# A change to a kernel

A Trainium2 kernel in raw Bass. Each change is traced through the code before it is run; then its result is given, and at the end why.

## The inputs

From the reference program:

~~~python
D_MODEL = 1024
BATCH = 1
SEQ = 128
DEPTH = 2
DEC_BATCH = 1
DEC_SEQ = 512
PAST_LEN = 128
GRID_W = 64
HEAD_DIM = 64
GQA_HEADS = 8
GQA_KV_HEADS = 2
GQA_GROUP = GQA_HEADS // GQA_KV_HEADS
GLA_HEADS = 4
GLA_DK = 64
GLA_DV = 128
GLA_RANK = 16
GLA_TAU = 16.0
GLA_CHUNK = 64
DIFF_HEADS = 4
DIFF_DV = 2 * HEAD_DIM
N_BRANCH = 3
BRANCH_W = 512
FFN_HIDDEN = ((8 * D_MODEL + 3 * 256 - 1) // (3 * 256)) * 256
ROPE_THETA = 10000.0
Q_BLOCK = 128
EPS = 1e-6
SPLIT_SIZES = (
    GQA_HEADS * HEAD_DIM, GQA_KV_HEADS * HEAD_DIM, GQA_KV_HEADS * HEAD_DIM,
    GLA_HEADS * GLA_DK, GLA_HEADS * GLA_DK, GLA_HEADS * GLA_DV, 2 * GLA_RANK, GLA_HEADS * GLA_DV,
    DIFF_HEADS * 2 * HEAD_DIM, DIFF_HEADS * 2 * HEAD_DIM, DIFF_HEADS * DIFF_DV,
    N_BRANCH * D_MODEL,
)
N_IN = sum(SPLIT_SIZES)
kernel_name = 'hybrid_diffusion_gqa_gla_diffattn_step'
~~~

The reference program's inputs, by name, type and shape:

~~~text
x_prompt: float32 [1, 128, 1024]
x_sample: float32 [1, 512, 1024]
c: float32 [1, 1024]
cache_gqa_k: float32 [1, 2, 128, 2, 64]
cache_gqa_v: float32 [1, 2, 128, 2, 64]
state_gla: float32 [1, 2, 2, 4, 64, 128]
cache_diff_k: float32 [1, 2, 128, 4, 2, 64]
cache_diff_v: float32 [1, 2, 128, 4, 128]
c_ctx: float32 [1024]
w_mod: float32 [2, 1024, 6144]
b_mod: float32 [2, 6144]
norm1: float32 [2, 1024]
norm2: float32 [2, 1024]
w_in: float32 [2, 1024, 6944]
gqa_q_norm: float32 [2, 64]
gqa_k_norm: float32 [2, 64]
gla_alpha_up: float32 [2, 2, 16, 256]
gla_alpha_bias: float32 [2, 2, 256]
gla_out_norm: float32 [2, 128]
diff_q_norm: float32 [2, 64]
diff_k_norm: float32 [2, 64]
diff_lambda: float32 [2, 4, 64]
diff_sub_norm: float32 [2, 128]
w_branch: float32 [2, 3, 512, 1024]
w_out: float32 [2, 1024, 1024]
w_ffn_in: float32 [2, 1024, 5632]
w_ffn_out: float32 [2, 2816, 1024]
~~~

## The kernel

This version passes the check below. Parts that the changes do not touch are left out, as marked.

~~~python
import math
from contextlib import ExitStack, contextmanager
import numpy as np
import concourse.bass as bass
from concourse import mybir
F32 = mybir.dt.float32
F32R = mybir.dt.float32r
I32 = mybir.dt.int32
ACT = mybir.ActivationFunctionType
ALU = mybir.AluOpType
AX = mybir.AxisListType
ds = bass.ds
P = 128
D = 1024
KT = D // P
DEPTH = 2
SEQ, DEC, PAST = 128, 512, 128
TT = (SEQ + DEC) // P
# ... lines 19 to 24 stand in the diff
RANK = 16
TAU = 16.0
CH = 64
NCH = T // CH
# ... lines 29 to 32 left out
W256 = 256
# ... lines 34 to 36 left out
K_ID, K_ONE, K_LAM = 0, 128, 258
# ... lines 38 to 44 left out
        self.sem, self.base, self.local = sem, 0, 0
    def step(self, ins, by=1):
        ins.then_inc(self.sem, by)
        self.local += by
        return self.sem, self.base + self.local
# ... lines 50 to 65 left out
    step = buf.ap[-1][0]
# ... lines 67 to 73 left out
class Stages:
    def __init__(self, nc, ctx):
        self.nc, self.ctx, self.sems = nc, ctx, {}
        at = self.at
# ... lines 78 to 85 left out
        def place(name, shape):
            t = at(name, shape, small[0])
            small[0] += -(-4 * int(np.prod(shape[1:])) // 32) * 32
            return t
        self.cst = place("cst", [P, K_COLS])
# ... lines 91 to 93 left out
        self.mod = place("mod", [P, 48, 2])
        self.aff = place("aff", [P, 2, KT, 2])
        self.nw = place("nw", [P, DEPTH, 2, KT])
        self.nlam = place("nlam", [P, DEPTH, 4])
# ... lines 98 to 100 left out
        self.sml = place("sml", [P, 160])
# ... lines 102 to 106 left out
        self.mrow = at("mrow", [P, 4, 512], 77824 + 8192)
# ... lines 108 to 138 left out
        self.g_sq = place("g_sq", [P, 2, P])
        self.rq = at("rq", [P, 8, TT, P], x1)
        self.glr = at("glr", [P, TT, BW], x1 + 20480)
        self.kv = at("kv", [P, 11, TT + 1, P], x0)
        a = x0 + 33792
        self.r_sq = at("r_sq", [P, 2 * T], a)
        self.r_t = at("r_t", [P, 2 * T], a + 5120)
        self.r_c = at("r_c", [P, 4, TT, HD], a + 10240)
# ... lines 147 to 157 stand in the diff
        self.gate = at("gate", [P, 2, T], x1 + 20480)
        self.gy = at("gy", [P, 2, T], x1 + 25600)
        n = x1 + 10240
        self.n_x = at("n_x", [P, 4, T], n)
        self.n_sq = at("n_sq", [P, 3, T], n + 10240)
        self.n_st = place("n_st", [P, 16])
        self.gH = at("gH", [P, 12, T], x0, F32R)
        self.gL = at("gL", [P, 12, T], x0 + 30720, F32R)
# ... lines 166 to 168 left out
        self.ps = ctx.enter_context(nc.psum_tensor("ps", [P, 8, 512], F32))
    def at(self, name, shape, offset, dt=F32):
        return self.nc.alloc_sbuf_tensor_at(name, shape, dt, offset=16512 + offset)
    def sem(self, name):
        if name not in self.sems:
            self.sems[name] = self.ctx.enter_context(self.nc.semaphore(name))
        return self.sems[name]
# ... lines 176 to 184 left out
def halves(ap):
    return ap.rearrange("p (h c) -> p h c", h=2)
def high_part(nc, m, act, slot, loaded, used=None):
# ... lines 188 to 207 left out
def next_low(engine, m, eng, nxt, to=None):
# ... lines 209 to 211 left out
def took_loads(sp, m, by=16):
    for slot in range(2):
# ... lines 214 to 216 left out
def load_out(sp, m, w, L, s, k0, nk, cols, slot, sem):
    src = w[ds(L, 1), k0 * P:(k0 + nk) * P, ds(s * cols, cols)].rearrange("a (k p) c -> p (a k) c", p=P)
# ... lines 219 to 231 left out
def transposed_tile(nc, m, slot, col, cols, nk, aH, aL, k0, pair, ks=None):
# ... lines 233 to 253 left out
def mod_slab(nc, pe, m, s, loaded, bank, at=None):
    pe.wait_ge(m.sem(f"mod_loaded{s % 4}"), 16 * loaded)
    return mod_groups(nc, m, m.modw[s % 4], bank, (s % 2) * W256 if at is None else at)
# ... lines 257 to 264 left out
def turn_mod(nc, m, n, bank, at=0):
    for t in range(n):
        last = nc.tensor.matmul(m.ps[:, bank, at + 2 * t:at + 2 * t + 2], m.mrow[:, t // 4, (t % 4) * P:(t % 4 + 1) * P],
                                m.sel[:, :], start=True, stop=True)
    return last
def add_mod_bias(nc, m, L, bank, t, n, at=0):
# ... lines 271 to 273 left out
def affine(nc, m, dve, order, L, n):
    first = (8, 32)[n]
    done = order.step(nc.vector.tensor_scalar(m.aff[:, n, :, :], m.mod[:, first:first + KT, :], 1.0, None, ALU.add))
# ... lines 277 to 281 left out
        last = nc.tensor.matmul(m.ps[:, bank + col // 512, col % 512:col % 512 + P],
                                m.n_st[:, 5 + n:6 + n].broadcast_to([P, P]), m.cst[:, K_ID:K_ID + P],
                                start=True, stop=True)
# ... lines 285 to 287 left out
        ins = engine.tensor_scalar(seg, seg, m.aff[:, which, k, c:c + 1], m.mod[:, (0, 24)[which] + k, c:c + 1],
                                   ALU.mult, ALU.add)
    return ins
def gla(nc, m, d, L, nxt):
    units = [(hp, dr) for hp in range(2) for dr in range(2)]
    def ds_at(idx, rows=slice(0, P)):
        tt, half = idx // 2, idx % 2
# ... lines 295 to 301 left out
                        sp.wait_ge(m.sem("slab_used"), 4 * u - 3 + j)
                    load_mod(sp, m, d, L, 8 + 4 * u + j)
                if u:
                    sp.wait_ge(m.sem("o_done"), 5 * u)
# ... lines 306 to 348 left out
                act.wait_ge(m.sem("slab_used"), 4 * u + 4)
# ... lines 350 to 379 left out
                    mod_slab(nc, pe, m, j, u + 1, 4 + j // 2).then_inc(m.sem("slab_used"), 1)
# ... lines 381 to 385 left out
                def scores(tt):
                    a = 5 * u + tt
                    if a >= 1:
                        pe.wait_ge(m.sem("a_masked"), a)
                    for hh in range(2):
                        h = slice(64 * hh, 64 * hh + 64)
                        last = nc.tensor.matmul(m.ps[:, 6 + hh, 0:P], tok(m.g_ki[h, :], tt),
                                                tok(m.g_qd[h, :], tt), start=True, stop=True)
                    last.then_inc(m.sem("a_done"), 1)
# ... lines 395 to 398 left out
                    pe.wait_ge(m.sem("mod_copied"), u)
# ... lines 400 to 422 left out
                    last.then_inc(m.sem("o_done"), 1)
                mod_slab(nc, pe, m, 3, u + 1, 5).then_inc(m.sem("slab_used"), 1)
# ... lines 425 to 436 left out
            def inverse(hp):
                return order.step(nc.vector.reciprocal(m.g_st[:, 40 + 10 * hp:50 + 10 * hp],
                                                       m.g_st[:, 20 + 10 * hp:30 + 10 * hp]))
# ... lines 440 to 477 left out
                    dve.wait_ge(m.sem("o_done"), 5 * u)
# ... lines 479 to 508 left out
                        dve.wait_ge(m.sem("o_done"), a - 1)
# ... lines 510 to 515 left out
                add_mod_bias(nc, m, L, 2, 16 + 8 * u, 8).then_inc(m.sem("mod_copied"), 1)
# ... lines 517 to 530 left out
                    dve.wait_ge(m.sem("o_done"), a + 1)
# ... lines 532 to 538 left out
            dve.wait_ge(m.sem("mod_copied"), 4)
# ... lines 540 to 546 left out
def project_attention(nc, m, d, L):
# ... lines 548 to 550 left out
    def place(s):
        if s < 4:
            return m.rq[:, 2 * s:2 * s + 2, :, :]
        b = {4: 8, 5: 0, 6: 2, 7: 4, 8: 6}[s]
        return m.kv[:, b:b + 2, 0:TT, :]
# ... lines 556 to 564 left out
    with m.block() as block:
# ... lines 566 to 595 left out
        def _(act):
# ... lines 597 to 608 left out
            def high(s):
# ... lines 610 to 612 left out
            for s in range(n):
# ... lines 614 to 622 left out
                            act.wait_ge(m.sem("turned"), turn + 1)
# ... lines 624 to 630 left out
                if s in normed:
# ... lines 632 to 637 left out
                                         ).then_inc(m.sem("squares"), 1)
# ... lines 639 to 641 left out
                    nc.scalar.activation(m.r_st[:, 1, 0:10 * nb], m.r_st[:, 0, 0:10 * nb], ACT.Sqrt, scale=1.0 / HD,
                                         bias=m.cst[:, K_LAM + 4:K_LAM + 5]).then_inc(m.sem("head_std"), 1)
                    q += 1
        @block.vector
        def _(dve):
# ... lines 647 to 649 left out
            for s, (_, kind) in enumerate(slabs):
# ... lines 651 to 656 left out
                dve.wait_ge(m.sem("squares"), q + 1)
# ... lines 658 to 664 left out
                marks = []
# ... lines 666 to 682 left out
                for b in range(nb):
                    xb = x[:, b, :, :].rearrange("p t (g u f) -> p (t g) u f", u=2, f=16)
                    tb = m.r_t[:, b * T:(b + 1) * T].rearrange("p (g u f) -> p g u f", u=2, f=16)[:, :, ::-1, :]
                    ins = nc.vector.tensor_tensor(xb, xb, tb, ALU.add)
                    if s == 4 or b == 0:
                        done = order.step(ins)
                if s == 4:
                    dve.wait_ge(*done)
                    for h in range(2):
                        ins = nc.vector.tensor_copy(m.kv[:, 10, 0:TT, (1 - h) * HD:(2 - h) * HD],
# ... lines 693 to 697 left out
        def _(pe):
            turn = 0
            for s in range(n):
                pe.wait_ge(m.sem("low_ready"), s + 1)
                for tt in range(TT):
# ... lines 703 to 706 left out
                    for after, buf, b, tiles, _ in turns[s]:
                        if after == tt:
                            pe.wait_ge(m.sem("normed"), s - 1)
                            if tiles > TT:
                                pe.wait_ge(m.sem("caches"), 6 * 16)
# ... lines 712 to 745 stand in the diff
            if more:
                for j in range(8):
                    if j >= 4:
                        sp.wait_ge(m.sem("slab_used"), j - 3)
                    load_mod(sp, m, d, L + 1, j)
            for j in range(2):
                next_load(sp, m, nxt, j, *(("slab_used", 8) if more else ()))
# ... lines 753 to 970 stand in the diff
                dve.wait_ge(*done)
                order.step(affine(nc, m, dve, order, L + 1, 0))
def merge(nc, m, d, L, nxt):
    rows = [m.rq[:, b, :, :] for b in range(4)] + \
           [m.glr[:, :, b * P:(b + 1) * P] for b in range(4)] + [m.rq[:, 4 + b, :, :] for b in range(4)]
    pairs = KT // 2
    with m.block() as block:
        @block.sync
        def _(sp):
            took_loads(sp, m)
            def loads(dp, first=0):
                for i in range(first, 3):
                    for kind in range(2):
                        sp.wait_ge(m.sem("low_ready"), dp * 6 + 2 * i + kind + 1)
                        load_merge(sp, m, d, L, dp, i, kind, m.sem(f"slab_loaded{kind}"))
# ... lines 986 to 992 left out
        def _(act):
            act.sem_inc(m.sem("gates_ready"), 2)
            act.sem_inc(m.sem("high_ready"), 1)
            nc.scalar.activation(m.sml[:, 20:40], m.sml[:, 0:20], ACT.Sqrt, scale=1.0 / P,
                                 bias=m.cst[:, K_LAM + 4:K_LAM + 5]).then_inc(m.sem("o_std"), 1)
            def high(dp, s):
                slot = s % 2
                act.wait_ge(m.sem(f"slab_loaded{slot}"), dp * 48 + 16 * (s // 2 + 1))
                act.wait_ge(m.sem("tile_done"), dp * 12 + 2 * s + 2)
# ... lines 1002 to 1008 stand in the diff
                if t == 8:
                    high(0, 1)
            def split(ks):
                for k in ks:
                    act.wait_ge(m.sem("mixed"), 4 * (k // 2 + 1))
                    nc.scalar.activation(m.hH[:, k, :], m.mix[:, k, :], ACT.Copy).then_inc(m.sem("mix_high"), 1)
            def round_(dp, first, last):
# ... lines 1016 to 1034 left out
        def _(dve):
            order = Signal(m.sem("dve_order"))
            dve.sem_inc(m.sem("low_ready"), 3)
            dve.sem_inc(m.sem("gated"), 2)
# ... lines 1039 to 1041 left out
            def low(dp, s):
                slot = s % 2
                n = SLAB if slot == 0 else 1024
                dve.wait_ge(m.sem("high_ready"), dp * 6 + s + 1)
                nc.vector.tensor_tensor(m.wL[:, slot, 0:n], m.raw[:, slot, 0:n], m.wH[:, slot, 0:n].bitcast(F32),
                                        ALU.subtract).then_inc(m.sem("low_ready"), 1)
# ... lines 1048 to 1055 stand in the diff
                    nc.vector.tensor_tensor(o, o, inv, ALU.mult).then_inc(m.sem("o_normed"), 1)
                if t == 8:
                    low(0, 1)
            def split(ks):
# ... lines 1060 to 1063 left out
            def round_(dp, first, last):
                for i in range(3):
# ... lines 1066 to 1072 left out
                    for c in range(2):
# ... lines 1074 to 1077 left out
                        nc.vector.tensor_tensor(halves(y), halves(m.gate[:, c, :]), m.ps[:, 4 + 2 * c:6 + 2 * c, 0:HALF],
                                                ALU.mult).then_inc(m.sem("gated"), 1)
                        dve.wait_ge(m.sem("gated"), dp * 6 + 2 * i + c + 1 + 2)
                        if i:
                            nc.vector.tensor_tensor(mix, mix, y, ALU.add).then_inc(m.sem("mixed"), 1)
                            dve.wait_ge(m.sem("mixed"), dp * 4 + 2 * i + c - 1)
            round_(0, True, False)
            for dp in range(1, pairs - 1):
                round_(dp, False, False)
            round_(pairs - 1, False, True)
            split((6, 7))
        @block.tensor
# ... lines 1090 to 1097 stand in the diff
                b = 2 * (2 + t % 2)
                for tt in range(CTX):
                    c = (tt % 2) * P + CH * (tt // 2)
                    nc.tensor.transpose(m.ps[:, b + tt // 2, c:c + P], rows[t][:, tt, :], m.cst[:, K_ID:K_ID + P])
                for h in range(2):
                    r = slice(CH * h, CH * h + CH)
                    c = 256 * (1 - h)
# ... lines 1105 to 1111 stand in the diff
            pe.wait_ge(m.sem("turned_low"), 12)
            def round_(dp, first):
                for i in range(3):
                    if not (first and i == 0):
                        pe.wait_ge(m.sem("low_ready"), dp * 6 + 2 * i + 3)
                        for c in range(2):
                            pe.wait_ge(m.sem("gates_ready"), dp * 6 + 2 * i + c + 1)
                            transposed_tile(nc, m, 0, c * P, W256, KT, m.hH, m.hL, 0, c).then_inc(m.sem("tile_done"), 1)
                    pe.wait_ge(m.sem("low_ready"), dp * 6 + 2 * i + 4)
                    for c in range(2):
                        pe.wait_ge(m.sem("gated"), dp * 6 + 2 * i + c + 1)
                        transposed_tile(nc, m, 1, c * P, W256, 4, m.oH, m.oL, 4 * i, 2 + c).then_inc(m.sem("tile_done"), 1)
# ... lines 1124 to 1126 left out
def add_gated(nc, m, k, gate_col, pair, signal):
    x = m.xT[:, ds(k, 1), :].rearrange("p a t -> p (a t)")
    src = psum_segments(m.ps, pair)
    for c, seg in enumerate(segments(x)):
        g = m.mod[:, ds(k + gate_col, 1), c:c + 1].rearrange("p a b -> p (a b)")
        ins = nc.vector.scalar_tensor_tensor(out=seg, in0=src[c], scalar=g, in1=seg, op0=ALU.mult, op1=ALU.add)
# ... lines 1133 to 1153 left out
def tile_count(slab):
    kind, _, _, s = slab
    return {OUT: 2, IN: 2, BACK: 1, COLS: 1 if s == 4 else 2, ROWS: TT}[kind]
def slab_size(slab):
    kind, _, nk, _ = slab
    return nk * (P if kind == BACK else W256)
def load_slab(sp, m, d, L, n, slab, sem):
    kind, f0, nk, s = slab
    to = m.slot_raw[n % 3][:, 0:slab_size(slab)].rearrange("p (k c) -> p k c", k=nk)
# ... lines 1163 to 1213 left out
def copy_gla_tile(nc, m, act, slab, c, t, done):
    kind, _, _, s = slab
    act.wait_ge(m.sem("tile_done"), done)
    if kind == ROWS:
        dst = m.lv if s < 2 else m.lg
# ... lines 1219 to 1223 left out
def head(nc, m, d):
    slabs = gla_slabs()
    N = len(slabs)
    at_load = loads_of(slabs)
    order8 = [0, 4, 1, 5, 2, 6, 3, 7]
    first = [sum(tile_count(x) for x in slabs[:n]) for n in range(N)]
# ... lines 1230 to 1238 left out
                    sp.wait_ge(m.sem("slab_used"), q - 4)
# ... lines 1240 to 1298 left out
                act.wait_ge(m.sem("slab_used"), 2 * p + 2)
# ... lines 1300 to 1394 left out
                    mod_groups(nc, m, m.head_w[q % 5], 6, part * W256).then_inc(m.sem("slab_used"), 1)
# ... lines 1396 to 1420 left out
def tail(nc, m, d, L):
    more = L + 1 < DEPTH
    slabs = tail_slabs(more)
    N = len(slabs)
# ... lines 1425 to 1428 left out
    tiles, norm_tile, t = [], [], 0
# ... lines 1430 to 1650 left out
                last.then_inc(m.sem("turned"), 1)
# ... lines 1652 to 1654 left out
                dve.wait_ge(m.sem("turned"), tt + 1)
# ... lines 1656 to 1672 left out
        for L in range(DEPTH):
# ... lines 1674 to 1693 left out
    same = j // CH == i // CH
# ... lines 1695 to 1701 left out
    for half, pos in enumerate((t // 64, t % 64)):
# ... lines 1703 to 1725 left out
~~~

## The check

Each version is built for the chip and then run in the instruction-level simulator with its race detector on. The run must end, and the outputs must be finite and agree with the reference within bounds. A version can fail by a data race, a semaphore race, a deadlock, NaN or inf, wrong values, a read of memory that it has not written, or a refusal by the build. The simulator fills memory that was never written with NaN and refuses most reads of bytes that still belong to an earlier tile. The race detector takes semaphore waits and drains, with what follows from them, as order. Queue order serves between TensorE's matmuls and transposes, except in the row-tile case below; on another engine it does not order a compute instruction's write after an earlier compute instruction's read, whatever the distance. It also counts as data races, when nothing orders them, two engines on one PSUM bank and 32-partition quadrant, reads included; two matmuls from different row tiles of one tiling mode into one bank and quadrant; and two Pool instructions in which different Q7 cores both read or both write the same 16 partitions, the cores being counted from each operand's start partition. A wait on an engine's compute instruction covers its earlier compute instructions. Most reads of SBUF or PSUM bytes last written under another tensor's name are refused, padding included.

## Change 1, to the kernel above

~~~diff
--- before.py
+++ after.py
@@ -19,6 +19,7 @@
 CTX = TT - 1
 HALF = 320
 TILE_AT = [0, 128, 384, 512, 256]
+POS = [0, 1, 3, 4, 2]
 T = 2 * HALF
 HD = 64
 BW = 512
@@ -147,11 +148,11 @@
         self.r_s = at("r_s", [P, 4, TT, HD], a + 15360)
         self.r_tab = at("r_tab", [P, 2, TT, HD], a + 20480)
         self.r_st = at("r_st", [P, 4, 20], a + 23040)
-        self.e = at("e", [P, 4, T], a)
-        self.eT = at("eT", [P, 2, TT, P], a + 10240)
-        self.a_st = at("a_st", [P, 32, 8], a + 15360)
-        self.o_sq = at("o_sq", [P, 2, 2, P], a + 16384)
-        self.a_q = at("a_q", [P, 4, 16], a + 18432)
+        self.e = at("e", [P, 3, 2 * T], a)
+        self.eT = at("eT", [P, 2, 10, P], a + 15360)
+        self.a_st = at("a_st", [P, 40, 8], a + 25600)
+        self.o_sq = at("o_sq", [P, P], a + 26880)
+        self.a_q = at("a_q", [P, 4, 16], a + 27392)
         self.oH = at("oH", [P, 12, T], x0, F32R)
         self.oL = at("oL", [P, 12, T], x0 + 30720, F32R)
         self.mix = at("mix", [P, KT, T], x1)
@@ -712,34 +713,64 @@
                             if turn:
                                 pe.wait_ge(m.sem("turned_copied"), turn)
                             for t in range(tiles):
-                                last = nc.tensor.transpose(m.ps[:, 6 + t // 4, (t % 4) * P:(t % 4 + 1) * P],
+                                to = POS[t] if turn < 4 else t
+                                last = nc.tensor.transpose(m.ps[:, 6 + to // 4, (to % 4) * P:(to % 4 + 1) * P],
                                                            buf[:, b, t, :], m.cst[:, K_ID:K_ID + P])
                             last.then_inc(m.sem("turned"), 1)
                             turn += 1
+KEYS = [[0, 1, 2, 3, TT], [TT, 0, 1, 2, 3]]
 def attention(nc, m, d, L, nxt):
-    def gqa(qt, h):
-        return (qt, h // 2, h % 2, 8 if h // 4 == h % 2 else 10, 9, h // 4 * HD, (h % 2) * HD, None)
-    def quad(j):
-        return (CTX, 2 * j, None, None, None, None, None, "gqa" if j < 2 else "diff")
-    items = []
+    more = L + 1 < DEPTH
+    steps = []
     for qt in range(CTX):
-        items += [(qt, 4 + h, mp, h, 4 + h, 0, 0, mp) for h in range(4) for mp in range(2)]
-        items += [quad(qt)] + [gqa(qt, h) for h in range(8)]
-    units = [i for i, it in enumerate(items) if it[7] != 0]
-    unit_of = {i: u for u, i in enumerate(units)}
-    def blocks(i):
-        return {"gqa": 4, "diff": 2}.get(items[i][7], TT)
-    def mixes(upto):
-        return sum(items[j][7] in (1, "diff") for j in units[:upto + 1])
-    keys = [0, 1, 2, 3, TT]
-    def pair(i, n):
-        return m.ps[:, 2 * (i % 3):2 * (i % 3) + 2, :].rearrange("p b c -> p (b c)")[:, 0:n * P]
-    def quad_scores(i):
-        return m.ps[:, 2 * (i % 3):2 * (i % 3) + 2, 0:2 * P].rearrange("p b (j c) -> p b j c", c=P)
-    def quad_st(i):
-        return m.a_q[:, items[i][1] // 2, :]
-    more = L + 1 < DEPTH
-    mod_at = {2 + 5 * j: j for j in range(8)} if more else {}
+        for j in range(4):
+            steps += [("gqa", qt, j), ("diff", qt, j)]
+        steps.append(("ctx gqa" if qt < 2 else "ctx diff", CTX, 2 * (qt % 2)))
+    S = len(steps)
+    kind_of = [kind for kind, _, _ in steps]
+    e_blocks = {"gqa": 10, "diff": 5, "ctx gqa": 4, "ctx diff": 2}
+    o_blocks = {"gqa": 1, "diff": 1, "ctx gqa": 2, "ctx diff": 2}
+    parts_of = {"gqa": 2, "diff": 1, "ctx gqa": 1, "ctx diff": 1}
+    mod_at = {2 + 3 * j: j for j in range(8)} if more else {}
+    chunks, of_step = [], []
+    def add_chunk(first, n, o, mod, by):
+        c = len(chunks)
+        chunks.append((first, n, o, mod, by, sum(x[4] == by for x in chunks) + 1))
+        of_step[-1].append(c)
+    for s, kind in enumerate(kind_of):
+        of_step.append([])
+        n, o = e_blocks[kind], s - 1 if s else None
+        first = 0
+        while n - first > 4 or (n - first == 4 and o is not None):
+            add_chunk(first, 4, None, None, "act")
+            first += 4
+        add_chunk(first, n - first, o, None, "act" if kind == "diff" and s and kind_of[s - 1] == "gqa" else "dve")
+        if s in mod_at:
+            add_chunk(0, 0, None, mod_at[s], "act")
+    of_step.append([])
+    add_chunk(0, 0, S - 1, None, "dve")
+    e_count = [sum(parts_of[k] for k in kind_of[:s]) for s in range(S)]
+    o_chunk = {o: c for c, (_, _, o, _, _, _) in enumerate(chunks) if o is not None}
+    mixes = [sum(k in ("diff", "ctx diff") for k in kind_of[:s]) for s in range(S)]
+    def freed(c):
+        return m.sem({"act": "chunk_copied_act", "dve": "chunk_copied_dve"}[chunks[c][4]]), chunks[c][5]
+    def done_of(c):
+        return sum(x[3] is None for x in chunks[:c + 1])
+    def turned(s):
+        return done_of(max(c for c in of_step[s] if chunks[c][1]))
+    def bank(c):
+        return m.ps[:, 6 + c % 2, :]
+    def score_set(s):
+        return m.ps[:, 3 * (s % 2):3 * (s % 2) + 3, :].rearrange("p b c -> p (b c)")
+    def both(s):
+        flat_set = score_set(s)
+        return bass.AP(flat_set.tensor, flat_set.offset, [list(flat_set.ap[0]), [896, 2], [1, T]])
+    def quad(s):
+        flat_set = score_set(s)
+        return bass.AP(flat_set.tensor, flat_set.offset, [list(flat_set.ap[0]), [1024, 2], [P, 2], [1, P]])
+    def quad_st(s):
+        kind, _, j = steps[s]
+        return m.a_q[:, (0 if kind == "ctx gqa" else 2) + j // 2, :]
     with m.block() as block:
         @block.sync
         def _(sp):
@@ -753,218 +784,231 @@
             next_loaded(sp, m, nxt)
         @block.tensor
         def _(pe):
-            def scores(i):
-                qt, qb, half, kb, *_ = items[i]
-                j = i - 3
-                if j in unit_of:
-                    pe.wait_ge(m.sem("p_copied"), unit_of[j] + 1)
-                elif j >= 0:
-                    pe.wait_ge(m.sem("exp_done"), j + 1)
-                b = 2 * (i % 3)
+            def scores(s):
+                kind, qt, j = steps[s]
+                b = 3 * (s % 2)
+                if s >= 2:
+                    pe.wait_ge(m.sem("exp_done"), 2 * (s - 2) + 2)
+                low, high = slice(0, 64), slice(64, 128)
                 if qt < CTX:
-                    h = slice(64 * half, 64 * half + 64)
-                    q = m.rq[h, qb, qt, :]
-                    nc.tensor.matmul(m.ps[:, b, :], q, m.kv[h, kb, 0:4, :].rearrange("p t c -> p (t c)"),
+                    if kind == "gqa":
+                        qb, pos, kb = j, POS[qt], ((8, 10), (10, 8))[j // 2]
+                    else:
+                        qb, pos, kb = 4 + j, qt, (j, j)
+                    nc.tensor.matmul(m.ps[:, b, :], m.rq[low, qb, pos, :],
+                                     m.kv[low, kb[0], 0:4, :].rearrange("p t c -> p (t c)"), start=True, stop=True)
+                    nc.tensor.matmul(m.ps[:, b + 2, :], m.rq[high, qb, pos, :],
+                                     m.kv[high, kb[1], 0:4, :].rearrange("p t c -> p (t c)"), start=True, stop=True)
+                    nc.tensor.matmul(m.ps[:, b + 1, 0:P], m.rq[low, qb, pos, :], m.kv[low, kb[0], TT, :],
                                      start=True, stop=True)
-                    last = nc.tensor.matmul(m.ps[:, b + 1, 0:P], q, m.kv[h, kb, TT, :], start=True, stop=True)
+                    last = nc.tensor.matmul(m.ps[:, b + 1, 384:512], m.rq[high, qb, pos, :], m.kv[high, kb[1], TT, :],
+                                            start=True, stop=True)
                 else:
-                    for half in range(2):
-                        for j in range(2):
-                            h = slice(64 * half, 64 * half + 64)
-                            kb = gqa(qt, 2 * (qb + j) + half)[3] if qb < 4 else qb - 4 + j
-                            last = nc.tensor.matmul(m.ps[:, b + half, j * P:(j + 1) * P], m.rq[h, qb + j, qt, :],
+                    for i in range(2):
+                        for half, h in enumerate((low, high)):
+                            if kind == "ctx gqa":
+                                qb, pos, kb = j + i, POS[CTX], ((8, 10), (10, 8))[j // 2][half]
+                            else:
+                                qb, pos, kb = 4 + j + i, CTX, j + i
+                            last = nc.tensor.matmul(m.ps[:, b + 2 * half, i * P:(i + 1) * P], m.rq[h, qb, pos, :],
                                                     m.kv[h, kb, CTX, :], start=True, stop=True)
                 last.then_inc(m.sem("scores"), 1)
-            def weigh(u):
-                i = units[u]
-                mp = items[i][7]
-                slot = (i - 1) % 4 if mp == 1 else i % 4
-                pe.wait_ge(m.sem("exp_done"), i + 1)
-                if mp in (1, "diff"):
-                    pe.wait_ge(m.sem("mixed"), mixes(u))
-                for n in range(blocks(i)):
-                    last = nc.tensor.transpose(m.ps[:, 2 * (i % 3) + n // 4, (n % 4) * P:(n % 4 + 1) * P],
-                                               m.e[:, slot, n * P:(n + 1) * P], m.cst[:, K_ID:K_ID + P])
-                last.then_inc(m.sem("p_turned"), 1)
-            def values(u):
-                qt, qb, _, _, vb, vc, _, mp = items[units[u]]
-                pe.wait_ge(m.sem("p_copied"), u + 1)
-                if u >= 2:
-                    pe.wait_ge(m.sem("o_copied"), u - 1)
-                if u in mod_at:
-                    pe.wait_ge(m.sem("mod_copied"), mod_at[u] + 1)
-                if qt < CTX:
-                    w = HD if mp is None else P
-                    for n, kt in enumerate(keys):
-                        last = nc.tensor.matmul(m.ps[:, 6 + u % 2, 0:w], m.eT[:, u % 2, n, :], m.kv[:, vb, kt, vc:vc + w],
-                                                start=(n == 0), stop=(n == len(keys) - 1))
+            def values(s, out):
+                kind, qt, j = steps[s]
+                for c in of_step[s]:
+                    if chunks[c][1]:
+                        pe.wait_ge(*freed(c))
+                eT = m.eT[:, s % 2, :, :]
+                if kind == "gqa":
+                    v = slice(j // 2 * HD, (j // 2 + 1) * HD)
+                    for n in range(5):
+                        for half in range(2):
+                            last = nc.tensor.matmul(out[half * HD:(half + 1) * HD, 0:P], m.kv[:, 9, KEYS[half][n], v],
+                                                    eT[:, 5 * half + n, :], start=(n == 0), stop=(n == 4))
+                elif kind == "diff":
+                    for n in range(5):
+                        last = nc.tensor.matmul(out[:, 0:P], eT[:, n, :], m.kv[:, 4 + j, KEYS[0][n], :],
+                                                start=(n == 0), stop=(n == 4))
+                elif kind == "ctx gqa":
+                    v = slice(j // 2 * HD, (j // 2 + 1) * HD)
+                    for i in range(2):
+                        for half in range(2):
+                            last = nc.tensor.matmul(out[half * HD:(half + 1) * HD, i * P:(i + 1) * P], m.kv[:, 9, CTX, v],
+                                                    eT[:, 2 * half + i, :], start=True, stop=True)
                 else:
-                    for n in range(blocks(units[u])):
-                        v = m.kv[:, 9, CTX, qb // 2 * HD:(qb // 2 + 1) * HD] if mp == "gqa" else m.kv[:, qb + n, CTX, :]
-                        w = HD if mp == "gqa" else P
-                        last = nc.tensor.matmul(m.ps[:, 6 + u % 2, n * w:(n + 1) * w], m.eT[:, u % 2, n, :], v,
+                    for i in range(2):
+                        last = nc.tensor.matmul(out[:, i * P:(i + 1) * P], eT[:, i, :], m.kv[:, 4 + j + i, CTX, :],
                                                 start=True, stop=True)
-                last.then_inc(m.sem("o_done"), 1)
+                return last
             scores(0)
             scores(1)
-            for i in range(len(items)):
-                if i + 2 < len(items):
-                    scores(i + 2)
-                if i in unit_of:
-                    weigh(unit_of[i])
-                    if unit_of[i] >= 1:
-                        values(unit_of[i] - 1)
-                    u = unit_of[i]
-                    if u in mod_at:
-                        j = mod_at[u]
-                        pe.wait_ge(m.sem("o_copied"), u - 1)
-                        mod_slab(nc, pe, m, j, j // 4 + 1, 6 + u % 2, 0).then_inc(m.sem("slab_used"), 1)
-            values(len(units) - 1)
+            for s in range(S + 1):
+                if s + 2 < S:
+                    scores(s + 2)
+                for c in of_step[s]:
+                    first, n, o, mod, _, _ = chunks[c]
+                    if c >= 2:
+                        pe.wait_ge(*freed(c - 2))
+                    if n:
+                        parts = parts_of[kind_of[s]]
+                        pe.wait_ge(m.sem("e_ready"), e_count[s] + min(parts, (first + n + 4) // 5))
+                        for i in range(n):
+                            b = first + i
+                            last = nc.tensor.transpose(bank(c)[:, i * P:(i + 1) * P], m.e[:, s % 3, b * P:(b + 1) * P],
+                                                       m.cst[:, K_ID:K_ID + P])
+                    if o is not None:
+                        last = values(o, bank(c)[:, n * P:])
+                    if mod is not None:
+                        last = mod_slab(nc, pe, m, mod, mod // 4 + 1, 6 + c % 2, 0)
+                        last.then_inc(m.sem("slab_used"), 1)
+                    else:
+                        last.then_inc(m.sem("chunk_done"), 1)
             if more:
-                pe.wait_ge(m.sem("p_copied"), len(units))
+                pe.wait_ge(m.sem("mod_copied"), 8)
                 turn_mod(nc, m, 16, 0).then_inc(m.sem("mod_turned"), 1)
         @block.gpsimd
         def _(pool):
             done = 0
-            for u, i in enumerate(units):
-                qt, qb, *_, mp = items[i]
-                if mp in (1, "diff"):
+            for kind, qt, j in steps:
+                if kind in ("diff", "ctx diff"):
                     done += 1
                     pool.wait_ge(m.sem("o_squared"), done)
-                    for j in range(1 if mp == 1 else 2):
-                        o = m.rq[:, qb + j, qt, :]
+                    for i in range(1 if kind == "diff" else 2):
+                        o = m.rq[:, 4 + j + i, qt, :]
                         nc.gpsimd.tensor_tensor(o, o, m.subn[:, L, :], ALU.mult).then_inc(m.sem("pool_order"), 1)
         @block.scalar
         def _(act):
-            def exp(i):
-                act.wait_ge(m.sem("maximum"), i + 1)
-                old = [u for u, j in enumerate(units) if j <= i - 4 or (items[j][7] == 1 and j - 1 <= i - 4)]
-                if old:
-                    act.wait_ge(m.sem("p_turned"), old[-1] + 1)
-                if items[i][0] < CTX:
-                    ins = nc.scalar.activation(m.e[:, i % 4, :], pair(i, TT), ACT.Exp, bias=m.a_st[:, i % 32, 0:1],
-                                               accum_out=m.a_st[:, i % 32, 1:2])
+            def exp(s):
+                act.wait_ge(m.sem("maximum"), s + 1)
+                if s >= 3:
+                    act.wait_ge(m.sem("chunk_done"), turned(s - 3))
+                if steps[s][1] < CTX:
+                    for half in range(2):
+                        nc.scalar.activation(m.e[:, s % 3, half * T:(half + 1) * T], both(s)[:, half, :], ACT.Exp,
+                                             bias=m.a_st[:, s, half:half + 1], accum_out=m.a_st[:, s, 2 + half:3 + half]
+                                             ).then_inc(m.sem("exp_done"), 1)
                 else:
                     for n in range(4):
-                        ins = nc.scalar.activation(m.e[:, i % 4, n * P:(n + 1) * P], quad_scores(i)[:, n // 2, n % 2, :],
-                                                   ACT.Exp, bias=quad_st(i)[:, n:n + 1], accum_out=quad_st(i)[:, 4 + n:5 + n])
-                ins.then_inc(m.sem("exp_done"), 1)
-            def copy(u):
-                i = units[u]
-                n = blocks(i)
-                act.wait_ge(m.sem("p_turned"), u + 1)
-                if u >= 2:
-                    act.wait_ge(m.sem("o_done"), u - 1)
-                nc.scalar.activation(m.eT[:, u % 2, 0:n, :].rearrange("p t c -> p (t c)"), pair(i, n), ACT.Copy
-                                     ).then_inc(m.sem("p_copied"), 1)
-            def square(u):
-                qt, qb, *_, mp = items[units[u]]
-                if mp in (1, "diff"):
-                    act.wait_ge(m.sem("o_copied"), u + 1)
-                    if mixes(u) > 2:
-                        act.wait_ge(m.sem("o_squared"), mixes(u) - 2)
-                    for j in range(1 if mp == 1 else 2):
-                        g = (qb + j - 4) * TT + qt
-                        ins = nc.scalar.activation(m.o_sq[:, mixes(u) % 2, j, :], m.rq[:, qb + j, qt, :], ACT.Square,
-                                                   accum_out=m.sml[:, g:g + 1])
-                    ins.then_inc(m.sem("o_squared"), 1)
+                        ins = nc.scalar.activation(m.e[:, s % 3, n * P:(n + 1) * P], quad(s)[:, n // 2, n % 2, :], ACT.Exp,
+                                                   bias=quad_st(s)[:, n:n + 1], accum_out=quad_st(s)[:, 4 + n:5 + n])
+                    ins.then_inc(m.sem("exp_done"), 2)
+            def square(s):
+                kind, qt, j = steps[s]
+                act.wait_ge(*freed(o_chunk[s]))
+                for i in range(1 if kind == "diff" else 2):
+                    g = (j + i) * TT + qt
+                    ins = nc.scalar.activation(m.o_sq[:, :], m.rq[:, 4 + j + i, qt, :], ACT.Square,
+                                               accum_out=m.sml[:, g:g + 1])
+                ins.then_inc(m.sem("o_squared"), 1)
             exp(0)
-            for i in range(len(items)):
-                if i + 1 < len(items):
-                    exp(i + 1)
-                if i in unit_of:
-                    copy(unit_of[i])
-                    if unit_of[i] >= 2:
-                        square(unit_of[i] - 2)
-                    if unit_of[i] in mod_at:
-                        u, j = unit_of[i], mod_at[unit_of[i]]
-                        act.wait_ge(m.sem("slab_used"), j + 1)
-                        nc.scalar.activation(m.mrow[:, j // 2, (j % 2) * W256:(j % 2 + 1) * W256],
-                                             m.ps[:, 6 + u % 2, 0:W256], ACT.Copy).then_inc(m.sem("mod_copied"), 1)
-                if i == (60 if more else 4):
+            for s in range(S + 1):
+                if s + 1 < S:
+                    exp(s + 1)
+                for c in of_step[s]:
+                    first, n, o, mod, by, _ = chunks[c]
+                    if mod is not None:
+                        act.wait_ge(m.sem("slab_used"), mod + 1)
+                        nc.scalar.activation(m.mrow[:, mod // 2, (mod % 2) * W256:(mod % 2 + 1) * W256],
+                                             bank(c)[:, 0:W256], ACT.Copy).then_inc(m.sem("mod_copied"), 1)
+                        act.sem_inc(m.sem("chunk_copied_act"), 1)
+                    elif by == "act":
+                        act.wait_ge(m.sem("chunk_done"), done_of(c))
+                        ins = nc.scalar.activation(m.eT[:, s % 2, first:first + n, :].rearrange("p t c -> p (t c)"),
+                                                   bank(c)[:, 0:n * P], ACT.Copy)
+                        if o is not None:
+                            _, qt, j = steps[o]
+                            ins = nc.scalar.activation(m.rq[:, j, POS[qt], :], bank(c)[:, n * P:(n + 1) * P], ACT.Copy)
+                        ins.then_inc(m.sem("chunk_copied_act"), 1)
+                if s >= 2 and kind_of[s - 2] in ("diff", "ctx diff"):
+                    square(s - 2)
+                if s == (28 if more else 3):
                     next_high(nc, m, act, nxt)
-            square(len(units) - 2)
-            square(len(units) - 1)
+            if kind_of[S - 1] in ("diff", "ctx diff"):
+                square(S - 1)
         @block.vector
         def _(dve):
             order = Signal(m.sem("dve_order"))
-            def maximum(i):
-                dve.wait_ge(m.sem("scores"), i + 1)
-                if items[i][0] < CTX:
-                    ins = nc.vector.tensor_reduce(m.a_st[:, i % 32, 0:1], pair(i, TT), AX.X, ALU.max, negate=True)
+            def maximum(s):
+                dve.wait_ge(m.sem("scores"), s + 1)
+                if steps[s][1] < CTX:
+                    ins = nc.vector.tensor_reduce(m.a_st[:, s, 0:2], both(s), AX.X, ALU.max, negate=True)
                 else:
-                    ins = nc.vector.tensor_reduce(quad_st(i)[:, 0:4].rearrange("p (b j) -> p b j", b=2), quad_scores(i),
+                    ins = nc.vector.tensor_reduce(quad_st(s)[:, 0:4].rearrange("p (b j) -> p b j", b=2), quad(s),
                                                   AX.X, ALU.max, negate=True)
                 ins.then_inc(m.sem("maximum"), 1)
-            def inverse(u):
-                i = units[u]
-                dve.wait_ge(m.sem("exp_done"), i + 1)
-                if items[i][0] == CTX:
-                    a = quad_st(i)
-                    done = order.step(nc.vector.reciprocal(a[:, 8:12], a[:, 4:8]))
-                    if items[i][7] == "diff":
+            def weigh(s):
+                kind = kind_of[s]
+                a = m.a_st[:, s, :]
+                e = m.e[:, s % 3, :]
+                if kind == "gqa":
+                    for half in range(2):
+                        dve.wait_ge(m.sem("exp_done"), 2 * s + half + 1)
+                        done = order.step(nc.vector.reciprocal(a[:, 4 + half:5 + half], a[:, 2 + half:3 + half]))
                         dve.wait_ge(*done)
-                        done = order.step(nc.vector.scalar_tensor_tensor(out=a[:, 12:14], in0=a[:, 4:6],
-                                                                         scalar=m.nlam[:, L, 0:1], in1=a[:, 10:12],
-                                                                         op0=ALU.mult, op1=ALU.mult))
-                        dve.wait_ge(*done)
-                        for j in range(2):
-                            first, second = [m.e[:, i % 4, n * P:(n + 1) * P] for n in (j, 2 + j)]
-                            ins = nc.vector.scalar_tensor_tensor(out=first, in0=second, scalar=a[:, 12 + j:13 + j],
-                                                                 in1=first, op0=ALU.mult, op1=ALU.add)
-                        ins.then_inc(m.sem("mixed"), 1)
+                        eh = e[:, half * T:(half + 1) * T]
+                        nc.vector.tensor_scalar(eh, eh, a[:, 4 + half:5 + half], None, ALU.mult
+                                                ).then_inc(m.sem("e_ready"), 1)
                     return done
-                n = TT * P
-                a = m.a_st[:, i % 32, :]
-                done = order.step(nc.vector.reciprocal(a[:, 2:3], a[:, 1:2]))
-                if items[i][7] == 1:
-                    b = m.a_st[:, (i - 1) % 32, :]
+                dve.wait_ge(m.sem("exp_done"), 2 * s + 2)
+                if kind == "diff":
+                    done = order.step(nc.vector.reciprocal(a[:, 4:6], a[:, 2:4]))
                     dve.wait_ge(*done)
-                    done = order.step(nc.vector.scalar_tensor_tensor(out=a[:, 3:4], in0=b[:, 1:2], scalar=m.nlam[:, L, 0:1],
-                                                                     in1=a[:, 2:3], op0=ALU.mult, op1=ALU.mult))
+                    done = order.step(nc.vector.scalar_tensor_tensor(out=a[:, 6:7], in0=a[:, 2:3], scalar=m.nlam[:, L, 0:1],
+                                                                     in1=a[:, 5:6], op0=ALU.mult, op1=ALU.mult))
                     dve.wait_ge(*done)
-                    nc.vector.scalar_tensor_tensor(out=m.e[:, (i - 1) % 4, 0:n], in0=m.e[:, i % 4, 0:n],
-                                                   scalar=a[:, 3:4], in1=m.e[:, (i - 1) % 4, 0:n],
-                                                   op0=ALU.mult, op1=ALU.add).then_inc(m.sem("mixed"), 1)
-                    done = order.step(nc.vector.reciprocal(a[:, 2:3], b[:, 1:2]))
+                    tail_, main = slice(T, T + P), slice(T + P, 2 * T)
+                    nc.vector.scalar_tensor_tensor(out=e[:, 0:512], in0=e[:, main], scalar=a[:, 6:7], in1=e[:, 0:512],
+                                                   op0=ALU.mult, op1=ALU.add)
+                    nc.vector.scalar_tensor_tensor(out=e[:, 512:T], in0=e[:, tail_], scalar=a[:, 6:7], in1=e[:, 512:T],
+                                                   op0=ALU.mult, op1=ALU.add).then_inc(m.sem("e_ready"), 1)
+                    return done
+                a = quad_st(s)
+                done = order.step(nc.vector.reciprocal(a[:, 8:12], a[:, 4:8]))
+                dve.wait_ge(*done)
+                if kind == "ctx gqa":
+                    eq = e[:, 0:512].rearrange("p (n c) -> p n c", n=4)
+                    nc.vector.tensor_tensor(eq, eq, a[:, 8:12].unsqueeze(2).broadcast_to([P, 4, P]), ALU.mult
+                                            ).then_inc(m.sem("e_ready"), 1)
+                    return done
+                done = order.step(nc.vector.scalar_tensor_tensor(out=a[:, 12:14], in0=a[:, 4:6], scalar=m.nlam[:, L, 0:1],
+                                                                 in1=a[:, 10:12], op0=ALU.mult, op1=ALU.mult))
+                dve.wait_ge(*done)
+                for j in range(2):
+                    first, second = e[:, j * P:(j + 1) * P], e[:, (2 + j) * P:(3 + j) * P]
+                    ins = nc.vector.scalar_tensor_tensor(out=first, in0=second, scalar=a[:, 12 + j:13 + j], in1=first,
+                                                         op0=ALU.mult, op1=ALU.add)
+                ins.then_inc(m.sem("e_ready"), 1)
                 return done
-            def out(u, done):
-                i = units[u]
-                qt, qb, half, _, _, _, oc, mp = items[i]
-                dve.wait_ge(*done)
-                dve.wait_ge(m.sem("o_done"), u + 1)
-                if qt == CTX:
-                    a = quad_st(i)
-                    if mp == "gqa":
-                        dst = m.rq[:, qb:qb + 2, qt, :].rearrange("p j (h c) -> p h j c", h=2)
-                        src = m.ps[:, 6 + u % 2, 0:4 * HD].rearrange("p (h j c) -> p h j c", h=2, j=2)
-                        inv = a[:, 8:12].rearrange("p (h j) -> p h j", h=2).unsqueeze(3).broadcast_to([P, 2, 2, HD])
-                    else:
-                        dst = m.rq[:, qb:qb + 2, qt, :]
-                        src = m.ps[:, 6 + u % 2, 0:2 * P].rearrange("p (j c) -> p j c", j=2)
-                        inv = a[:, 8:10].unsqueeze(2).broadcast_to([P, 2, P])
-                    nc.vector.tensor_tensor(dst, src, inv, ALU.mult).then_inc(m.sem("o_copied"), 1)
-                    return
-                if mp is None and half == 0:
-                    dve.wait_ge(m.sem("scores"), i + 2)
-                w = HD if mp is None else P
-                nc.vector.tensor_scalar(m.rq[:, qb, qt, oc:oc + w], m.ps[:, 6 + u % 2, 0:w], m.a_st[:, i % 32, 2:3],
-                                        None, ALU.mult).then_inc(m.sem("o_copied"), 1)
+            def out(s, src):
+                kind, qt, j = steps[s]
+                if kind == "gqa":
+                    return nc.vector.tensor_copy(m.rq[:, j, POS[qt], :], src[:, 0:P])
+                if kind == "diff":
+                    return nc.vector.tensor_scalar(m.rq[:, 4 + j, qt, :], src[:, 0:P], m.a_st[:, s, 4:5], None, ALU.mult)
+                src = src[:, 0:2 * P].rearrange("p (j c) -> p j c", j=2)
+                if kind == "ctx gqa":
+                    return nc.vector.tensor_copy(m.rq[:, j:j + 2, POS[CTX], :], src)
+                inv = quad_st(s)[:, 8:10].unsqueeze(2).broadcast_to([P, 2, P])
+                return nc.vector.tensor_tensor(m.rq[:, 4 + j:6 + j, CTX, :], src, inv, ALU.mult)
             maximum(0)
             maximum(1)
-            marks = []
-            for i in range(len(items)):
-                if i in unit_of and items[i][7] != 1:
-                    marks.append(inverse(unit_of[i]))
-                elif items[i][7] == 0:
-                    marks.append(inverse(unit_of[i + 1]))
-                if i + 2 < len(items):
-                    maximum(i + 2)
-                if i in unit_of and unit_of[i] >= 1:
-                    out(unit_of[i] - 1, marks[unit_of[i] - 1])
-                if i == (62 if more else 6):
+            for s in range(S + 1):
+                if s < S:
+                    weigh(s)
+                if s + 2 < S:
+                    maximum(s + 2)
+                for c in of_step[s]:
+                    first, n, o, mod, by, _ = chunks[c]
+                    if by == "dve":
+                        dve.wait_ge(m.sem("chunk_done"), done_of(c))
+                        if n:
+                            ins = nc.vector.tensor_copy(m.eT[:, s % 2, first:first + n, :].rearrange("p t c -> p (t c)"),
+                                                        bank(c)[:, 0:n * P])
+                        if o is not None:
+                            ins = out(o, bank(c)[:, n * P:])
+                        ins.then_inc(m.sem("chunk_copied_dve"), 1)
+                if s == (30 if more else 5):
                     next_low(nc.vector, m, dve, nxt)
-            out(len(units) - 1, marks[-1])
             if more:
                 dve.wait_ge(m.sem("mod_turned"), 1)
                 done = order.step(add_mod_bias(nc, m, L + 1, 0, 0, 16))
@@ -1002,7 +1046,11 @@
                 n = SLAB if slot == 0 else 1024
                 nc.scalar.activation(m.wH[:, slot, 0:n], m.raw[:, slot, 0:n], ACT.Copy).then_inc(m.sem("high_ready"), 1)
             for t in range(12):
-                act.wait_ge(m.sem("turned"), t + 1)
+                if t < 4:
+                    nc.scalar.activation(m.oH[:, t, :], m.rq[:, t, :, :].rearrange("p t c -> p (t c)"), ACT.Copy
+                                         ).then_inc(m.sem("turned_high"), 1)
+                    continue
+                act.wait_ge(m.sem("turned"), t - 3)
                 pair = 2 + t % 2
                 nc.scalar.activation(halves(m.oH[:, t, :]), m.ps[:, 2 * pair:2 * pair + 2, 0:HALF], ACT.Copy
                                      ).then_inc(m.sem("turned_high"), 1)
@@ -1048,8 +1096,14 @@
             for t in range(12):
                 dve.wait_ge(m.sem("turned_high"), t + 1)
                 pair = 2 + t % 2
-                nc.vector.tensor_tensor(halves(m.oL[:, t, :]), m.ps[:, 2 * pair:2 * pair + 2, 0:HALF],
-                                        halves(m.oH[:, t, :]).bitcast(F32), ALU.subtract).then_inc(m.sem("turned_low"), 1)
+                high = m.oH[:, t, :].bitcast(F32)
+                if t < 4:
+                    ins = nc.vector.tensor_tensor(m.oL[:, t, :], m.rq[:, t, :, :].rearrange("p t c -> p (t c)"), high,
+                                                  ALU.subtract)
+                else:
+                    ins = nc.vector.tensor_tensor(halves(m.oL[:, t, :]), m.ps[:, 2 * pair:2 * pair + 2, 0:HALF],
+                                                  halves(high), ALU.subtract)
+                ins.then_inc(m.sem("turned_low"), 1)
                 if 1 <= t < 5:
                     o = m.rq[:, 3 + t, :, :]
                     inv = m.sml[:, 40 + TT * (t - 1):40 + TT * t].unsqueeze(2).broadcast_to([P, TT, P])
@@ -1090,8 +1144,8 @@
         def _(pe):
             pe.sem_inc(m.sem("tile_done"), 4)
             steps = [(c, k) for c in range(2) for k in range(KT)]
-            for t in range(12):
-                if t >= 2:
+            for t in range(4, 12):
+                if t >= 6:
                     pe.wait_ge(m.sem("turned_low"), t - 1)
                 if t >= 8:
                     pe.wait_ge(m.sem("o_normed"), t - 7)
@@ -1105,7 +1159,7 @@
                     last = nc.tensor.transpose(m.ps[:, b + h, c:c + CH], rows[t][r, CTX, :],
                                                m.cst[r, K_ID + CH * h:K_ID + CH * h + CH])
                 last.then_inc(m.sem("turned"), 1)
-                for c, k in steps[4 * t // 3:4 * (t + 1) // 3]:
+                for c, k in steps[2 * t - 8:2 * t - 6]:
                     last = transposed_tile(nc, m, 0, c * P, W256, KT, m.hH, m.hL, 0, c, [k])
                     if k == KT - 1:
                         last.then_inc(m.sem("tile_done"), 1)
~~~

### Trace

1. The diff in order.
- `POS = [0, 1, 3, 4, 2]` is added.
- SBUF: `e` becomes [P,3,1280], `eT` [P,2,10,P], `a_st` [P,40,8], `o_sq` [P,P], and `a_q` moves.
- `project_attention`: transposes of turns 0 to 3 go to column block `POS[t]` of banks 6 and 7.
- `attention` plan: `items` and `units` become `steps` and `chunks`, with score sets of three banks (0-2, 3-5) and chunk banks 6 and 7.
- `attention` PE: `scores`, `values` and the chunk loop, with `exp_done`, `e_ready`, `chunk_done` and the `chunk_copied_*` pair.
- `attention` Pool: `rq[:, 4+j+i, qt, :]` is multiplied after `o_squared`.
- `attention` ACT: two exps per step, chunk copies, and a `sem_inc` after the mod copy.
- `attention` DVE: `weigh` normalises `e` for the gqa kinds and mixes its two halves for the diff kinds, with copies and outputs by chunk.
- `merge`: tiles 0 to 3 are read straight from `rq`; tiles 4 to 11 are still turned.

2. Space. `e` takes 3*1280*4 = 15360 bytes, so `eT` at a+15360 is clear. `eT` takes 10240 and ends at 25600. `a_st` takes 1280 and ends at 26880, `o_sq` 512 to 27392, `a_q` 256 to 27648. With a = x0+33792 the end is x0+61440, where `oL` also ends. `kv` takes 11*6*128*4 = 33792 and ends at a. Nothing overlaps.

3. Step and chunk counts. Each `qt` gives 9 steps, so S = 36, below the 40 rows of `a_st`. Step 0 (gqa, 10 blocks) makes chunks (0,4), (4,4) and (8,2). Step 1 (diff) makes (0,4) and (4,1,o=0) on ACT. Step 2 makes (0,4), (4,4) and (8,2,o=1) on DVE. Step 8 (ctx gqa) makes (0,4) and (4,0,o=7). Step 9 ends in (8,2,o=8), which is 2+2 blocks = 512 columns. The last chunk is (0,0,o=35). No chunk passes one bank.

4. Does the score layout match its readers? `both(s)` has step 896 and length 640. Half 0 covers 0:640, that is bank b in full and b+1 columns 0:128. Half 1 covers 896:1536, that is b+1 columns 384:512 and then bank b+2. The order is main, tail for half 0 and tail, main for half 1, as `KEYS` says. The diff mix takes `main` = 768:1280 against 0:512 and `tail_` = 640:768 against 512:640. The values agree.

5. Which row tiles write those banks? In `scores(0)`, kind gqa, b = 0:
- first: `m.rq[low, qb, pos, :]` into `m.ps[:, b, :]`, bank 0;
- second: `m.rq[high, ...]` into `m.ps[:, b + 2, :]`, bank 2;
- third: `m.ps[:, b + 1, 0:P], m.rq[low, ...]`, bank 1;
- fourth: `m.ps[:, b + 1, 384:512], m.rq[high, ...]`, bank 1.

`low` is partitions 0-63 and `high` 64-127. Third and fourth both have K = 64 and M = 128, hence one tiling mode with row tiles at 0 and 64. Both write all four quadrants of bank 1.

6. Does anything order the third before the fourth? They are adjacent, and no `wait_ge` stands between them. The only increment is `last.then_inc(m.sem("scores"), 1)` on the fourth. The check gives queue order to TensorE instructions except between two matmuls from different row tiles of one tiling mode into one bank and quadrant. The Trainium skill's PSUM page states that two TensorE writes from different row tiles of one mode into one bank and quadrant raise a collision. The disjoint ranges 0:128 and 384:512 therefore do not help.

7. Is this the removed code's pattern? There one item used a single `half` for both b and b+1, and the quad wrote `b + half`, so within one item each row tile had its own bank. The new context branch uses `b + 2 * half`, which keeps banks 0 and 2 apart. Only the non-context branch shares b+1. A middle trip, s = 17 (qt 1, diff, j = 3; b = 3), meets it in bank 4, and so does the last non-context step, s = 34 (b = 0), in bank 1. It occurs in 32 of 36 steps per layer.

8. `values` for gqa: `out[half * HD:(half + 1) * HD, 0:P]` takes eT over all 128 rows, so there is one row tile and two column tiles. Partitions 0-63 and 64-127 are different quadrants, so interleaved `start=(n == 0)` groups do not clear each other's bits. Transposes of the same chunk precede them with K = 128 and are complete values, so a cleared bit costs no data.

9. Reuse of `e` and `eT`. exp(3) overwrites slot 0 after `turned(0)`. A copy into `eT[:, 0]` at step 2 waits for a `chunk_done` later than `values(0)`, issued in step 1's last chunk. Both close.

10. Mod chunks. The ACT copy carries `mod_copied`, while `act.sem_inc(m.sem("chunk_copied_act"), 1)` is separate. PE frees the bank at c+2 by `freed(c - 2)`, which reads only that second semaphore. The PSUM page says a sequencer increment is no completion signal for an earlier engine instruction. The copy of `bank(c)` may thus be unordered with PE's next write there. This is a second suspect of the same class, in the layer with `more`.

11. `merge`: `steps[2 * t - 8:2 * t - 6]` for t = 4..11 gives 0:2 up to 14:16, all 16 steps. `turned` rises 8 times and ACT waits t-3, so 1 to 8. PE at t = 6 waits `turned_low` 5, which means tile 4 is out of its pair. These counts hold.

12. Forecast: the run should be flagged in the first `scores(0)` of layer 0, where two row tiles write bank 1 unordered. That is certain on every schedule, because the pair is adjacent with no wait. The mod-chunk release is met later. No deadlock or wrong value was found before it.

Verdict before the run: it fails with a data race (chance of passing: 6 in 100).

### Result

The version failed with a data race.

~~~text
PsumBankConflict: PSUM bank conflict (core 0): PE WRITE(ps) and the earlier PE WRITE(ps) both use PSUM bank 1, partitions 0-31, and nothing orders them: the earlier instruction is PE instruction #2433 and engine PE is only synchronized with PE instructions through #2430. PSUM collision: two Tensor Engine matmuls from different row tiles (stationary operands at SBUF partitions 0 and 64, tiling mode 64x128) write the same PSUM bank quadrant (partitions 0-127 and 0-127) without ordering. The PE array runs different row tiles of one tiling mode concurrently; on trn2 this is NRT error 1004 (PSUM_COLLISION) at 4 or more fp32 columns per matmul and silently wrong sums at 1-2 columns.
Prior Instruction I-4104 :  PE Matmult out=[dt.float32@ps_set+512:[[4096, 128], [1, 128]]] in=[dt.float32@kv_115_set+6784:[[8448, 64], [1, 128]], dt.float32@rq_113_set:[[5120, 64], [1, 128]]] start_tensor_calc=True stop_tensor_calc=True tile_size=(64, 128) tile_position=(0, 0) 
Current Instruction I-4105 :  PE Matmult out=[dt.float32@ps_set+896:[[4096, 128], [1, 128]]] in=[dt.float32@kv_115_set+548992:[[8448, 64], [1, 128]], dt.float32@rq_113_set+327680:[[5120, 64], [1, 128]]] start_tensor_calc=True stop_tensor_calc=True tile_size=(64, 128) tile_position=(64, 0)  update:S[scores]++1
~~~

## Trying a fix

Steps 5 and 6 found it: I-4104 (#2433, `ps_set+512`, tile (0, 0)) and I-4105 (`ps_set+896`, tile (64, 0)) are the two tail matmuls in bank 1, with PE synchronized only through #2430. A wait must part them. Step 10's mod release is mended as well.

~~~diff
--- before.py
+++ after.py
@@ -801,5 +801,6 @@
                                      m.kv[high, kb[1], 0:4, :].rearrange("p t c -> p (t c)"), start=True, stop=True)
                     nc.tensor.matmul(m.ps[:, b + 1, 0:P], m.rq[low, qb, pos, :], m.kv[low, kb[0], TT, :],
-                                     start=True, stop=True)
+                                     start=True, stop=True).then_inc(m.sem("low_tail"), 1)
+                    pe.wait_ge(m.sem("low_tail"), sum(x[1] < CTX for x in steps[:s + 1]))
                     last = nc.tensor.matmul(m.ps[:, b + 1, 384:512], m.rq[high, qb, pos, :], m.kv[high, kb[1], TT, :],
                                             start=True, stop=True)
@@ -911,4 +912,5 @@
                         nc.scalar.activation(m.mrow[:, mod // 2, (mod % 2) * W256:(mod % 2 + 1) * W256],
                                              bank(c)[:, 0:W256], ACT.Copy).then_inc(m.sem("mod_copied"), 1)
+                        act.wait_ge(m.sem("mod_copied"), mod + 1)
                         act.sem_inc(m.sem("chunk_copied_act"), 1)
                     elif by == "act":
~~~

The fourth matmul now starts only after the third has completed, and the count, 1 to 32 over the non-context steps, matches one increment each. The ACT wait puts the mod copy and all earlier chunk copies before the release. Neither wait depends on another engine's later work, so no deadlock arises. Two risks remain: the new semaphore relies on the left-out `block` resetting it, as for the others, and the single `o_sq` buffer is rewritten without a wait. Chance of passing: 72 in 100.

The patched version failed with a data race.

~~~text
RaceCondition: Single-core race (core 0)
WRITE(o_sq_125) without proper synchronization with prior op WRITE(o_sq_125) which is Activation instruction #373, but this WRITE is only synchronized with Activation instructions through #372.
Prior Instruction I-5498 : ACT Activation wait:S[chunk_copied_dve]>=15 out=[dt.float32@o_sq_125_set:[[128, 128], [1, 128]], dt.float32@sml_66_set+17:[[160, 128], [1, 1]]] in=[dt.float32@rq_113_set+4736:[[5120, 128], [1, 128]], 0, 1, 0] func=ActivationFunctionType.Square  update:S[o_squared]++1
Current Instruction I-5509 : ACT Activation wait:S[chunk_copied_dve]>=16 out=[dt.float32@o_sq_125_set:[[128, 128], [1, 128]], dt.float32@sml_66_set+4:[[160, 128], [1, 1]]] in=[dt.float32@rq_113_set+3072:[[5120, 128], [1, 128]], 0, 1, 0] func=ActivationFunctionType.Square 
~~~

### A second try, on top of the first

The bank 1 conflict is gone, and a fault that it hid now shows: Activation instruction #373 (I-5498) and I-5509 both write `o_sq`, and ACT is synchronized only through #372. The change cut `o_sq` to one [P, P] buffer and dropped the `o_squared` wait. I-5498 is the square of qt 2, diff, j = 3 (column 3 * 5 + 2 = 17), I-5509 the first of the next context step (column 4). The waits on `chunk_copied_dve`, 15 and 16, order the ACT reads after DVE but do not reach back to #373. The two squares of one "ctx diff" step have no wait between them either, and only the second increments. A repair must make every square wait for the one before. Counting `o_squared` per square does so within the full space; Pool then counts likewise.

~~~diff
--- before.py
+++ after.py
@@ -873,7 +873,7 @@
             for kind, qt, j in steps:
                 if kind in ("diff", "ctx diff"):
-                    done += 1
-                    pool.wait_ge(m.sem("o_squared"), done)
                     for i in range(1 if kind == "diff" else 2):
+                        done += 1
+                        pool.wait_ge(m.sem("o_squared"), done)
                         o = m.rq[:, 4 + j + i, qt, :]
                         nc.gpsimd.tensor_tensor(o, o, m.subn[:, L, :], ALU.mult).then_inc(m.sem("pool_order"), 1)
@@ -899,7 +899,9 @@
                 for i in range(1 if kind == "diff" else 2):
                     g = (j + i) * TT + qt
-                    ins = nc.scalar.activation(m.o_sq[:, :], m.rq[:, 4 + j + i, qt, :], ACT.Square,
-                                               accum_out=m.sml[:, g:g + 1])
-                ins.then_inc(m.sem("o_squared"), 1)
+                    before = sum({"diff": 1, "ctx diff": 2}.get(k, 0) for k in kind_of[:s]) + i
+                    if before:
+                        act.wait_ge(m.sem("o_squared"), before)
+                    nc.scalar.activation(m.o_sq[:, :], m.rq[:, 4 + j + i, qt, :], ACT.Square,
+                                         accum_out=m.sml[:, g:g + 1]).then_inc(m.sem("o_squared"), 1)
             exp(0)
             for s in range(S + 1):
~~~

Each square now follows the completion of the previous one, so no two writes of `o_sq` stay unordered. The total is 16 + 2 * 2 = 20 increments per layer on both ACT and Pool, and ACT waits only for its own earlier work, so no deadlock follows. Pool multiplies a block only after its own square. What remains open is the rest of the layer and `merge`, which the run has not yet reached; their printed orders appear to close. Chance of passing: 82 in 100.

The patched version passed the check.

The run confirms in the simulator both places that the messages named; it was not run on a chip. The patch cures both faults and gives up the overlap of the two tails. The mod-copy wait was not tested alone. "A repair must make every square wait for the one before" is too wide: squares two steps apart were already ordered, except that of step 34 after that of step 32. Only the first square of steps 26, 34 and 35, and the second square within steps 26 and 35, lacked order.

## Why change 1 failed

Queue order between TensorE instructions stops at two matmuls from different row tiles of one tiling mode into one bank and quadrant, as the check and the PSUM page state. Disjoint columns of one bank do not lift that. Before the change each row tile within one item wrote a bank of its own. The increment sits on the low tail itself, so it signals completion: a cure, not a silencing.

A chip is harmed as well: the PSUM page measured error 1004 at 4 or more fp32 columns, and each tail has 128.

The second rule is that two ACT writes of the same bytes need a wait or a drain that reaches the first, as the second run's message shows. Before the change a slot per parity and per `j`, with a wait on `o_squared`, supplied it. A square two steps later was in general still covered, because an ACT chunk copy issued before it waits on `chunk_done`, which leads through PE and DVE to an exp issued after the earlier square. In adjacent steps that exp comes before the earlier square. At step 34 the cover also fails, since ACT issues no exp and no chunk copy between the squares of steps 32 and 34. No printed line reads `o_sq`, and the sums go to separate columns of `sml`, so no wrong output is shown to follow from this second fault.

The trace in hindsight. The forecast was right about the first fault, and steps 5 and 6 decided it. Step 7 is false in "s = 17 (qt 1, diff, j = 3; b = 3)": with nine steps per `qt`, that step is s = 16 with b = 0, so bank 1, while s = 17 is `ctx gqa`. Its 32 of 36 and its s = 34 hold. Step 3 leaves out the mod chunk that kernel steps 2 and 8 each gain when `more` is true. Step 1's "two exps per step" is false for the context steps, which issue four.

The trace missed `o_sq`: step 2 counts its bytes, and step 9 looks at the reuse of `e` and `eT` but not at that buffer. Step 10's separate `act.sem_inc` was not reached by the first run, and both later runs had a wait on `mod_copied` before it, so its unordered form stays not run. The patched version keeps that wait.

To carry over. When a change packs matmuls from different row tiles into shared PSUM banks, list bank and quadrant for each output: two such row tiles of one mode in one bank and quadrant must be ordered by a semaphore wait or a drain, directly or through other engines, even on disjoint columns. When a change shrinks a scratch buffer, check that each write of it is ordered after the earlier writes of the same bytes.
